# A change to a kernel

A Trainium2 kernel in Tile. Each change is traced through the code before it is run; then its result is given, and at the end why.

## The inputs

From the reference program:

~~~python
D_MODEL = 1024
BATCH = 1
SEQ = 512
DEPTH = 2
GRID_W = 64
CTX_LEN = 256
HEAD_DIM = 64
A_HEADS = 8
A_KV_HEADS = 2
A_WINDOW = 128
A_BLOCK = 128
B_HEADS = 8
NA_ROWS = 8
NA_COLS = 16
QA_W = A_HEADS * HEAD_DIM
KVA_W = A_KV_HEADS * HEAD_DIM
QKVB_W = B_HEADS * HEAD_DIM
EVEN_SPLITS = (QA_W, QA_W + KVA_W, QA_W + 2 * KVA_W, QA_W + 2 * KVA_W + QKVB_W, QA_W + 2 * KVA_W + 2 * QKVB_W)
EVEN_IN = QA_W + 2 * KVA_W + 3 * QKVB_W
EVEN_OUT = (A_HEADS + B_HEADS) * HEAD_DIM
C_HEADS = 16
C_Q_RANK = 384
C_KV_RANK = 256
C_NOPE = 64
C_ROPE = 32
C_V = 64
C_IN = C_Q_RANK + C_KV_RANK + C_ROPE
C_OUT = C_HEADS * C_V
Q_BLOCK = 128
D_FF = 4 * D_MODEL
N_EVEN = (DEPTH + 1) // 2
N_ODD = DEPTH // 2
ROPE_THETA = 10000.0
NORM_EPS = 1e-6
NEG_INF = -1e30
kernel_name = 'hybrid_prefix_dit_block'
~~~

The reference program's inputs, by name, type and shape:

~~~text
x: float32 [1, 512, 1024]
c: float32 [1, 1024]
ctx: float32 [1, 256, 1024]
c_ctx: float32 [1024]
ada_w: float32 [2, 1024, 6144]
ada_b: float32 [2, 6144]
norm_mix: float32 [2, 1024]
norm_mlp: float32 [2, 1024]
mlp_w1: float32 [2, 1024, 4096]
mlp_w2: float32 [2, 4096, 1024]
e_w_in: float32 [1, 1024, 2304]
e_w_out: float32 [1, 1024, 1024]
a_q_norm: float32 [1, 64]
a_k_norm: float32 [1, 64]
a_sink: float32 [1, 8]
b_q_norm: float32 [1, 64]
b_k_norm: float32 [1, 64]
b_rpb: float32 [1, 8, 15, 31]
o_w_in: float32 [1, 1024, 672]
o_qa_norm: float32 [1, 384]
o_kva_norm: float32 [1, 256]
o_w_uq: float32 [1, 384, 1536]
o_w_ukv: float32 [1, 256, 2048]
o_qn_nope: float32 [1, 64]
o_qn_rope: float32 [1, 32]
o_kn_nope: float32 [1, 64]
o_kn_rope: float32 [1, 32]
o_w_out: float32 [1, 1024, 1024]
~~~

## The kernel

This version passes the check below. Parts that the changes do not touch are left out, as marked.

~~~python
from collections import defaultdict
from contextlib import ExitStack
import numpy as np
import concourse.bass as bass
import concourse.tile as tile
from concourse import mybir
from concourse._compat import with_exitstack
F32 = mybir.dt.float32
F32R = mybir.dt.float32r
BF16 = mybir.dt.bfloat16
AF = mybir.ActivationFunctionType
ALU = mybir.AluOpType
AX = mybir.AxisListType
NL = 512
NCX = 256
NT = NL + NCX
EPS = 1e-6
RPB_PAD = 24
SEG = ((0, NL), (NL, NCX))
WCOLS = 1024
UNITS0_OF = {"kva": 0, "qa01": 1, "qa23": 2, "kqb0": 3, "kqb1": 4, "kqb2": 5, "kqb3": 6}
class Clock:
    LAG = {("pe", "act"): 0.2, ("pe", "dve"): 0.2, ("act", "pe"): 0.25, ("dve", "pe"): 0.25, ("pool", "pe"): 0.2,
           ("pool", "dve"): 0.08, ("dma", "pe"): 0.0, (None, "pe"): 0.0}
    def __init__(self):
        self.t = defaultdict(float)
        self._done = defaultdict(lambda: (0.0, None))
        self._used = defaultdict(lambda: (0.0, None))
# ... lines 29 to 39 left out
    def done(self, a, eng="pe"):
# ... lines 41 to 92 left out
class Engine:
    def __init__(self, eng, name, clock):
        self.eng, self.name, self.clock = eng, name, clock
# ... lines 96 to 102 left out
class Ring:
    def __init__(self, clock, pool, tags, shape, dtype=F32):
        self.clock, self.pool, self.shape, self.dtype = clock, pool, shape, dtype
        self.free = [(0.0, t) for t in tags]
        self.held = {}
    def ready(self):
        return min(self.free)[0] if self.free else None
    def need(self, n):
        return Need(self, n)
    def get(self, name, shape=None, dtype=None):
        slot = min(self.free)
        self.free.remove(slot)
        t = self.pool.tile(list(shape or self.shape), dtype or self.dtype, tag=slot[1], bufs=1, name=name)
        self.clock.set_done(t, slot[0], None)
        self.clock.set_used(t, slot[0], None)
        self.held[t.tensor.name] = slot[1]
        return t
    def put(self, t):
        n = t.tensor.name
        self.free.append((self.clock.used(t), self.held.pop(n)))
class Need:
    def __init__(self, ring, n):
        self.ring, self.n = ring, n
# ... lines 126 to 128 left out
class Slots:
    def __init__(self, tiles):
        self.free = list(tiles)
        self.gone = []
    def drop(self, t):
        self.gone.append(t)
        self.free = [f for f in self.free if f is not t]
    def ready(self):
        return 0.0 if self.free else None
    def get(self):
        return self.free.pop(0)
    def put(self, t):
        if not any(t is g for g in self.gone):
            self.free.append(t)
def weave(clock, streams):
    live = []
# ... lines 145 to 212 left out
):
    nc = tc.nc
    ctx.enter_context(tc.manual_schedule())
    ck = Clock()
# ... lines 217 to 223 left out
    wp = ctx.enter_context(tc.tile_pool(name="wp", bufs=1))
    sm = ctx.enter_context(tc.tile_pool(name="sm", bufs=4))
    pp = ctx.enter_context(tc.tile_pool(name="pp", bufs=1, space=bass.MemoryType.PSUM))
# ... lines 227 to 230 left out
    def banks(*ids):
        return Ring(ck, pp, [f"b{i}" for i in ids], [128, 512])
# ... lines 233 to 276 left out
    class Weights:
        def __init__(self, seq):
            self.seq, self.at = seq, 0
            self.raws = ring(wp, "raw", 3, [128, WCOLS])
            self.his = ring(wp, "wh", 3, [128, WCOLS], F32R)
            self.los = ring(wp, "wl", 3, [128, WCOLS], F32R)
            self.loaded, self.split = [], []
            self.spare = 0
# ... lines 285 to 292 left out
        def pump(self, force=False):
            while self.loaded and self.his.ready() is not None and (
                    force or ck.done(self.loaded[0][0]) <= ck.t["pe"]):
# ... lines 296 to 303 left out
        def take(self, name):
            if not self.split:
                self.load()
                self.pump(True)
            w = self.split.pop(0)
            assert w[2] == name, (w[2], name)
            self.pump()
            return w[0:2]
        def release(self, w):
            self.his.put(w[0])
            self.los.put(w[1])
            self.pump()
    def pick(n, psum):
        a = ck.t["act"] + 0.19 + n / 1200
        d = ck.t["dve"] + 0.07 + n / (960 if psum else 1920)
        return act if a < d else dve
    def copy(dst, src, psum=True):
        e = pick(src.free_size(), psum)
        if e is act:
# ... lines 323 to 325 left out
    def pick2(n):
        d = ck.t["dve"] + 0.07 + n / 960
        p = ck.t["pool"] + 0.3 + 2.3 * n / 1000
# ... lines 329 to 332 left out
    def hi_of(dst, src, g=None):
        e = pick(src.free_size(), True)
        if e is act:
            act.activation(dst, src, AF.Copy, scale=1.0 if g is None else g)
        elif g is None:
# ... lines 338 to 340 left out
    def lo_of(dst, src, hi, g=None):
        if g is None:
# ... lines 343 to 345 left out
    def tile8(wt):
        wh, wl = wt
        return lambda k: (wh[:, k * 128:(k + 1) * 128], wl[:, k * 128:(k + 1) * 128])
    def mm3(ps, w, a, first, last):
        wh, wl = w
        ah, al = a
        mm(ps, wh, ah, start=first, stop=False)
        mm(ps, wh, al, start=False, stop=False)
        mm(ps, wl, ah, start=False, stop=last)
    def cols(hl, t0, n):
        h, l = hl
        return lambda k: (h[:, k, t0:t0 + n], l[:, k, t0:t0 + n])
    def gemm(ps, w, a, kt=8):
        for k in range(kt):
            mm3(ps, w(k), a(k), k == 0, k == kt - 1)
    def mm3t(ps, a, w, first, last):
        wh, wl = w
        ah, al = a
        mm(ps, ah, wh, start=first, stop=False)
        mm(ps, ah, wl, start=False, stop=False)
        mm(ps, al, wh, start=False, stop=last)
    UNITS0 = ["kva", "qa01", "qa23"] + [x for i in range(4) for x in (f"kqb{i}", f"vb{i}")]
    seq = []
    for i, u in enumerate(UNITS0):
        if u[0] == "v":
            seq.append((e_w_v[int(u[2])], u))
        else:
            seq += [(e_w_in[UNITS0_OF[u], j], f"{u}_{j}") for j in range(2)]
    seq += [(e_w_out[m], f"eo{m}") for m in range(8)]
    def mlp_seq(layer):
        for c in range(4):
            for f in range(8):
                yield mlp_w1[layer, c * 8 + f], f"w1_{layer}_{c}_{f}"
# ... lines 379 to 388 stand in the diff
    sT = cp.tile([128, 8, 32], F32, name="sT")
    mod = [cp.tile([128, 48, 2], F32, name=f"mod{i}") for i in range(2)]
    def silu():
        dve.memset(sT, 0.0)
        e_c = sm.tile([128, 8, 2], F32, tag="ec", bufs=1, name="e_c")
        act.activation(e_c, cc_sb, AF.Exp, scale=-1.0)
        dve.tensor_scalar(e_c, e_c, 1.0, None, op0=ALU.add)
# ... lines 396 to 398 left out
    def ada_load(ring_, layer, j, e, k):
        raw = ring_.get(f"ada_raw{layer}{j}{e}{k}", [128, 4, 256])
        src = ada_w[layer, k * 128:(k + 1) * 128, j * 2048:(j + 1) * 2048]
# ... lines 402 to 407 left out
    def ada_finish(ps, mring, rows_, layer, j):
        row = rows_.get(f"ada_row{layer}{j}", [128, 512])
        copy(row, ps)
        yield [row, mring]
        pt = mring.get(f"ada_pt{layer}{j}", [128, 4, 128])
# ... lines 413 to 415 left out
        for cond in range(2):
            dve.tensor_tensor(
                mod[layer][:, 16 * j:16 * j + 16, cond].rearrange("p (g c) -> p g c", g=4),
                pt.rearrange("p c (g o) -> p o g c", g=4)[:, cond],
                adab_sb[:, layer, 16 * j:16 * j + 16].rearrange("p (g c) -> p g c", g=4),
                op=ALU.add,
            )
        mring.put(pt)
    def ada_stream(bank, mring, rows_, parts):
        steps = [(layer, j, e, k) for layer, j in parts for e in range(2) for k in range(8)]
        W.spare = 1
        yield [W.raws]
        nxt = ada_load(W.raws, *steps[0])
        ps = None
        for i, (layer, j, e, k) in enumerate(steps):
            raw = nxt
            yield [raw] + ([bank] if ps is None else [])
            if ps is None:
                ps = bank.get(f"ada_ps{layer}{j}")
            ada_mm(ps, e, k, raw)
            W.raws.put(raw)
            if i + 1 < len(steps):
                nxt = ada_load(W.raws, *steps[i + 1])
            if k == 7 and e == 1:
                yield [rows_]
                yield from ada_finish(ps, mring, rows_, layer, j)
                bank.put(ps)
                ps = None
        W.spare = 0
        W.load()
    def coefs(layer, which):
        a = cp.tile([128, 8, 2], F32, name=f"coef{layer}{which}")
        sc = mod[layer][:, 24 * which + 8:24 * which + 16, :]
        for cond in range(2):
            dve.scalar_tensor_tensor(
                a[:, :, cond], sc[:, :, cond], 1.0, norms_sb[:, which, layer, :],
                op0=ALU.add, op1=ALU.mult)
        return a, mod[layer][:, 24 * which:24 * which + 8, :]
    def gate(layer, which):
        return mod[layer][:, 24 * which + 16:24 * which + 24, :]
# ... lines 456 to 471 left out
    def run(g):
        for _ in g:
            pass
# ... lines 475 to 478 left out
    def spread(r, y, t0, n, p=(0, 128)):
        for t in range(n // 128):
            c = t0 // 128 + t
            mm(r[p[0]:p[1], t * 128:(t + 1) * 128], y[:, c:c + 1].to_broadcast([128, p[1] - p[0]]), ident,
               start=True, stop=True, skip_group_check=True)
    class Fold:
        def __init__(self, mring, xt, T, cf, tags, name):
            self.x, self.T, self.cf, self.name, self.mring = xt, T, cf, name, mring
            self.hh = area(tags[0]).tile([128, 8, T + 2], F32R, tag=tags[0], name=f"hh_{name}")
            self.hl = area(tags[1]).tile([128, 8, T + 2], F32R, tag=tags[1], name=f"hl_{name}")
            b = cf[1]
            copy(self.hh[:, :, NL:NL + 2], b, False)
            dve.tensor_tensor(self.hl[:, :, NL:NL + 2], b, self.hh[:, :, NL:NL + 2].bitcast(F32), op=ALU.subtract)
            self.parts = [(0, 0, NL, 0)] + ([(1, NL, NCX, NL + 2)] if T == NT else [])
        def put(self, k):
            a = self.cf[0]
            for si, t0, n, c0 in self.parts:
                act.activation(self.hh[:, k, c0:c0 + n], self.x[:, k, t0:t0 + n], AF.Copy, scale=a[:, k, si:si + 1])
                dve.scalar_tensor_tensor(self.hl[:, k, c0:c0 + n], self.x[:, k, t0:t0 + n], a[:, k, si:si + 1],
                                         self.hh[:, k, c0:c0 + n].bitcast(F32), op0=ALU.mult, op1=ALU.subtract)
            sq = sqs().get(f"nsq_{self.name}{k}")
            act.activation(sq[:, 0:self.T], self.x[:, k, 0:self.T], AF.Square)
            if k == 0:
                self.acc = sq
            elif k < 7:
                pool.tensor_tensor(self.acc[:, 0:self.T], self.acc[:, 0:self.T], sq[:, 0:self.T], op=ALU.add)
                sqs().put(sq)
            else:
                self.last = sq
        def stat(self):
            nb = self.T // 128
            st = self.mring.get(f"nst_{self.name}", [128, 16])
            for i, sq in enumerate((self.acc, self.last)):
                stats(st, sq, i, 2, nb)
                sqs().put(sq)
            box = []
            run(rsq([(st[:, 0:nb], 0, 1.0 / 1024)], nb, self.name, box))
            self.mring.put(st)
            self.r = qgs().get(f"fr_{self.name}")
            return box[0]
        def spread(self, y):
            for si, t0, n, _ in self.parts:
                r = self.mring.get(f"nr_{self.name}{si}")
                spread(r, y, t0, n)
                copy(self.r[:, t0:t0 + n], r[:, 0:n])
                self.mring.put(r)
        def free(self):
            qgs().put(self.r)
        def segs(self):
# ... lines 528 to 530 left out
        def evac(self, ps, seg, dst, box):
            _, _, parts, sh = seg
            if sh is not None:
                b = sm.tile([128, 2], F32, tag="bs", bufs=6, name=f"bs_{ps.tensor.name}")
                dve.tensor_copy(b, ps[:, sh:sh + 2])
                box.append(b)
            for si, t0, n, o in parts:
                dve.tensor_tensor(dst[:, t0:t0 + n], ps[:, o:o + n], self.r[:, t0:t0 + n], op=ALU.mult)
    class Half:
        def __init__(self, name, emit, locs, chunks, dst, ready, sdone=None, vdone=None, sink=None):
            self.name, self.emit, self.locs, self.chunks, self.dst, self.ready = name, emit, locs, chunks, dst, ready
            self.sdone, self.vdone, self.sink = sdone or (lambda: None), vdone or (lambda: None), sink
            self.vready = lambda: True
            self.scored = 0
            self.p = [None, None]
    class LazyV:
        def __init__(self, f):
            self.f = f
        def __getitem__(self, h):
            return self.f(h)
    def scores(halves, S, P, sums, h, turn):
        for i, hf in enumerate(halves):
# ... lines 553 to 590 left out
            for l in ls:
                S.put(l)
# ... lines 593 to 595 left out
            hf.two = bool(loc) or sink is not None
# ... lines 597 to 599 left out
    def values(halves, M, O, P, PT, RB, sums):
        for hf in halves:
# ... lines 602 to 605 left out
            def pv(ci):
                kn, v, b0, nb, _ = hf.chunks[ci]
# ... lines 608 to 611 left out
                PT.put(pts.pop(ci))
            for ci in range(nch):
                kn, v, b0, nb, cs = hf.chunks[ci]
                w = nb * 128
                yield [M, PT] + hf.p
# ... lines 617 to 621 left out
                pts[ci] = PT.get(f"pt_{hf.name}{ci}")
                copy(pts[ci][0:kn, 0:2 * w], pt[0:kn, 0:2 * w])
                M.put(pt)
                if ci == nch - 1:
                    for p in hf.p:
                        P.put(p)
                if ci:
                    yield [pts[ci - 1]] + ([O] if o is None else [])
                    if o is None:
                        o = O.get(f"o_{hf.name}")
# ... lines 632 to 646 left out
            yield [RB]
            rb = RB.get(f"rb_{hf.name}")
# ... lines 649 to 651 left out
            RB.put(rb)
            O.put(o)
            hf.vdone()
    def gemms(jobs, M):
        for job in jobs:
            yield [job.ready]
            yield from job.gemm(M)
            job.done = True
    def preps(jobs, M):
        for job in jobs:
            yield [lambda: job.done or job.early]
            yield from job.prep(M)
            job.prepped = True
    def finishes(jobs, M):
        for job in jobs:
            yield [lambda: job.prepped]
            yield from job.finish(M)
    class Job:
        def __init__(self, name, ready=None):
            self.name, self.ready = name, ready or (lambda: True)
            self.done, self.early, self.prepped = False, False, False
        def prep(self, M):
            yield from ()
    class Wide(Job):
# ... lines 676 to 681 stand in the diff
            w = tile8(wt)
            for i, seg in enumerate(self.segs):
                t0, n = seg[0], seg[1]
                a = cols(self.a, t0, n)
                yield [M, wt[0], wt[1], self.a[0], self.a[1]]
                ps = M.get(f"g_{self.name}{t0}")
                for k in range(8):
                    mm3(ps[:, 0:n], w(k), a(k), k == 0, k == 7)
                    if k < 7:
                        yield []
                if i == len(self.segs) - 1:
                    W.release(wt)
                self.evac(ps, seg)
                M.put(ps)
    GCUTS = [(0, 64), (64, 128), (192, 128), (320, 128), (448, 64), (512, 128), (640, 128)]
    def square(dst, src):
        n = src.free_size()
        if ck.t["act"] + 0.19 + n / 1200 < ck.t["pool"] + 0.3 + 2.3 * n / 1000:
# ... lines 700 to 712 left out
    def mixer0(hh, hl, ap, oT):
        S, O, M, A = banks(0, 1, 2), banks(3), banks(4, 5, 6), banks(7)
        P = ring(ap, "P", 3, [128, 2, 648])
        PT = ring(ap, "PT", 3, [128, 512])
        RB = ring(ap, "rb", 1, [128, 256])
        SU = ring(ap, "su", 3, [128, 2, 2, 2])
        QK = ring(ap, "s", 10, [128, NT], F32R)
        RAW = ring(ap, "ur", 5, [128, 2, 256])
        SQ = ring(ap, "usq", 2, [128, 512])
        VT = ring(ap, "vt", 1, [128, NT])
# ... lines 723 to 736 left out
        jobs, halves, named, finished = [], [], {}, []
        ha = lambda k, b: (hh[:, k, b * 128:(b + 1) * 128], hl[:, k, b * 128:(b + 1) * 128])
        class Unit(Job):
            def __init__(self, name, tiles):
                super().__init__(name)
                self.early = True
                self.tiles = tiles
                self.normed = [t for t in tiles if t[0] != "v"]
                self.cw = 128 * len(self.normed)
                self.r, self.out = [], {}
            def weights(self, wt):
                return lambda k: tuple(x[:, (k % 4) * 256:(k % 4 + 1) * 256] for x in wt[k // 4])
            def gemm(self, M):
                wt = [W.take(f"{self.name}_{j}") for j in range(2)]
                w = self.weights(wt)
                for b in range(3):
                    yield [M, RAW, wt[0][1], wt[1][1]]
                    ps = M.get(f"g_{self.name}{b}", [128, 2, 256])
                    for i in range(2):
                        for k in range(8):
                            mm3t(ps[:, i, :], ha(k, 2 * b + i), w(k), k == 0, k == 7)
                            if b == 2 and i == 1 and k == 3:
                                W.release(wt[0])
                            if k % 2 and not (i == 1 and k == 7):
                                yield []
                    if b == 2:
                        W.release(wt[1])
                    self.evac(b, [ps[:, i, :] for i in range(2)], ps)
                    M.put(ps)
            def evac(self, b, parts, whole=None):
                r = RAW.get(f"ur_{self.name}{b}", [128, 2, self.cw])
                if self.cw == 256 and whole is not None:
                    copy(r, whole)
                elif whole is not None:
                    copy(r, whole[:, :, 0:128])
                    copy(va[:, 2 * b:2 * b + 2, :], whole[:, :, 128:256])
                else:
                    for i, p in enumerate(parts):
                        copy(r[:, i, :], p[:, 0:128])
                        copy(va[:, 2 * b + i, :], p[:, 128:256])
                self.r.append(r)
# ... lines 778 to 838 left out
            def turn(self, x, sn, t, u):
# ... lines 840 to 861 left out
        class V(Wide):
            def __init__(self, i, box):
                super().__init__(f"vb{i}", (hh, hl), SEG)
                self.box = box
            def begin(self):
                yield [VT]
                self.vt = VT.get(f"vt_{self.name}")
            def evac(self, ps, seg):
                t0, n = seg
                if t0 == 0:
                    copy(self.vt[:, 0:NL].rearrange("p (g r j) -> p r g j", g=8, r=8),
                         ps.rearrange("p (r g j) -> p r g j", r=8, g=8))
                else:
                    copy(self.vt[:, t0:t0 + n], ps[:, 0:n])
# ... lines 876 to 896 left out
        def qk(ps, h, q, qc, kd, kl, k0, n, last=True):
# ... lines 898 to 903 left out
        def window_pair(i):
            g = i // 2
            key = ("qa01", "qa23")[i // 2], i % 2
# ... lines 907 to 947 left out
        def na_pair(i):
# ... lines 949 to 951 left out
            class KQ(Unit):
                def gemm(self, M):
                    yield [TO]
                    t = TO.get(f"toep{i}")
                    for r in range(8):
                        o0 = 2 * i * 480 + (7 - r) * 32
                        pool.dma_start(t[r * 16:r * 16 + 16, :], rpb[:, o0:o0 + 736])
                    box["toep"] = t
                    yield from super().gemm(M)
                def prep(self, M):
                    if i == 0:
                        BT.free.append((ck.used(tab), "z1"))
# ... lines 964 to 972 left out
                    yield from super().prep(M)
            jobs.append(KQ(kn_, [("k", 3, None, g_kb, 8), ("q", 2, None, g_qb, 4)]))
            jobs.append(V(i, box))
            kk = lambda h: (named[kn_, 0][h], named[kn_, 0][2])
            q = lambda: named[kn_, 1]
            def cemit(blocks):
                def emit(h, c):
                    for b, n in enumerate(blocks):
                        qk(c[:, b, :], h, q(), n * 128, *kk(h), NL, NCX)
# ... lines 982 to 996 left out
            for f in range(2):
                ns = (2 * f, 2 * f + 1)
                chunks = list(ctxc)
                for c, (c0, kn) in enumerate(((0, 64), (64, 128), (192, 128), (320, 128), (448, 64))):
# ... lines 1001 to 1003 left out
                def dst(o, r, f=f):
                    d = oT[:, 4 + i, 0:NL].rearrange("p (r c j) -> p c r j", r=8, c=4)
# ... lines 1006 to 1010 left out
                halves.append(Half(f"b{i}{f}", cemit(ns), [local(f)], chunks, dst, ready, sdone))
                halves[-1].vready = lambda: vn_ in named
            def dstc(o, r):
                dve.tensor_tensor(oT[:, 4 + i, NL:NT], o, r, op=ALU.mult)
# ... lines 1015 to 1021 left out
            halves.append(Half(f"bc{i}", cemit((4, 5)), [], ctxc, dstc, ready, sdonec, vdonec))
            halves[-1].vready = lambda: vn_ in named
# ... lines 1024 to 1027 left out
        wt = [W.take(f"kva_{j}") for j in range(2)]
        w = kva.weights(wt)
        six = banks(0, 1, 2, 3, 4, 5)
        ps = [six.get(f"g_kva{b}", [128, 256]) for b in range(6)]
        for k in range(8):
            for b in range(6):
                mm3t(ps[b], ha(k, b), w(k), k == 0, k == 7)
        for b in range(3):
            kva.evac(b, [ps[2 * b], ps[2 * b + 1]])
        for x in wt:
            W.release(x)
        kva.done = True
        turn = [0]
        weave(ck, [values(halves, M, O, P, PT, RB, SU), scores(halves, S, P, SU, 0, turn), scores(halves, S, P, SU, 1, turn), finishes(jobs, M), preps(jobs, M),
                   ada_stream(A, M, PT, [(0, 1), (0, 2)]), gemms(jobs[1:], M)])
    def mixer1(fold):
        S, O, M = banks(0, 1, 2), banks(3), banks(4, 5, 6, 7)
        lr = big.tile([128, 2, 3072], F32R, tag="A", name="lr")
        kb = big.tile([128, 8, NT], F32R, tag="B", name="kb")
        zt = late.tile([128, 4096], F32, tag="oT1", name="zt")
        zq = zt[:, 0:1536].rearrange("p (k t) -> p k t", k=3)
        zkv = zt[:, 1536:3072].rearrange("p (k t) -> p k t", k=2)
        rope = zt[:, 3072:4096].rearrange("p (a t) -> p a t", a=2)
        act.dma_start(rope[64:96], rope96_in)
        tab = late.tile([128, 640], F32, tag="rope", name="ropeq")
        act.dma_start(tab, ropeq_in)
        qcos, qsin = tab[:, 0:128].rearrange("p (b d) -> p b d", b=4), tab[:, 128:].rearrange("p (x d) -> p x d", d=32)
        cq = tuple(lr[:, s, 0:1536].rearrange("p (k t) -> p k t", k=3) for s in range(2))
        ckv = tuple(lr[:, s, 1536:3072].rearrange("p (k t) -> p k t", k=2) for s in range(2))
        named, jobs, fins, halves, lateP = {}, [], [], [], {}
        sq_, qg_ = sqs(), qgs()
        R = slice(64, 96)
        a3 = (fold.hh, fold.hl)
        class Low(Wide):
            def __init__(self, name, k, nk, z, dst, gcol, rank, segs, sh):
                super().__init__(name, a3, segs)
                self.k, self.nk, self.z, self.dst, self.gcol, self.rank, self.sh = k, nk, z, dst, gcol, rank, sh
            def begin(self):
                yield [qg_]
                self.t, self.b = qg_.get(f"lt_{self.name}"), []
            def evac(self, ps, seg):
                fold.evac(ps, seg, self.t, self.b)
                z = self.z[:, self.k]
                for si, t0, n, o in seg[2]:
                    act.activation(z[:, t0:t0 + n], self.t[:, t0:t0 + n], AF.Identity, bias=self.b[0][:, si:si + 1])
            def finish(self, M):
                T = self.dst[0].shape[2]
# ... lines 1075 to 1094 left out
                for t0, n in SEG[:1 + (T == NT)]:
                    yield [box[0], M]
                    r = M.get(f"lr_{self.name}{t0}")
                    spread(r, box[0], t0, n)
# ... lines 1099 to 1105 left out
        class Rot(Wide):
            def __init__(self):
                super().__init__("oi5", a3, fold.segs())
            def begin(self):
                yield [qg_]
                self.t, self.b = qg_.get("kr_t"), []
            def evac(self, ps, seg):
                fold.evac(ps, seg, self.t, self.b)
                for si, t0, n, o in seg[2]:
                    act.activation(self.t[R, t0:t0 + n], self.t[R, t0:t0 + n], AF.Identity,
                                   bias=self.b[0][R, si:si + 1])
            def gemm(self, M):
                yield from super().gemm(M)
                fold.free()
                mlapool()
            def finish(self, M):
# ... lines 1122 to 1132 left out
                yield from rsq([(st[:, 0:6], 0, 1.0 / 32)], 6, "kr", box)
                M.put(st)
                yield [M, lambda: len(sq_.free) == 2, sq_]
                pr = M.get("pr_kr")
                mm(pr[R, :], perm9[R, :], kg[R, 0:NL], start=True, stop=True)
                t1, t2 = sq_.get("t1_kr"), sq_.get("t2_kr")
                dve.tensor_tensor(t1[R, 0:NL], pr[R, :], rope[R, 1, :], op=ALU.mult)
                M.put(pr)
                dve.scalar_tensor_tensor(t2[R, 0:NL], kg[R, 0:NL], g_kr[R], rope[R, 0, :], op0=ALU.mult, op1=ALU.mult)
                dve.tensor_tensor(t2[R, 0:NL], t2[R, 0:NL], t1[R, 0:NL], op=ALU.add)
                for t0, n in SEG:
                    yield [M, box[0]]
                    r = M.get(f"r_kr{t0}")
                    spread(r, box[0], t0, n, (64, 96))
                    if t0 == 0:
                        dve.tensor_tensor(t1[R, t0:t0 + n], t2[R, 0:NL], r[R, 0:n], op=ALU.mult)
# ... lines 1149 to 1154 left out
                for j in (0, 4):
                    act.activation(kb[R, j + 1:j + 4, :], kb[R, j:j + 1, :].bitcast(F32).to_broadcast([32, 3, NT]),
                                   AF.Copy)
                sq_.put(t1)
                sq_.put(t2)
                named["kr"] = True
        for k in range(2):
            jobs.append(Low(f"oi{3 + k}", k, 2, zkv, ckv, 10, 256, fold.segs(), {} if k == 0 else jobs[0].sh))
# ... lines 1163 to 1178 stand in the diff
        def out_tile():
            if "o" not in lateP:
                lateP["o"] = late.tile([128, 8, NL], F32, tag="oT1", name="oT1")
            return lateP["o"]
        class SlotView:
            def __init__(self, key):
                self.key = key
            @property
            def free(self):
                return lateP[self.key].free if lateP else []
            def ready(self):
                return lateP[self.key].ready() if lateP else None
            def get(self, name=None, shape=None):
# ... lines 1192 to 1208 stand in the diff
                    lent.append(out_tile().rearrange("p k t -> p (k t)")[:, 6 * NL:6 * NL + NT].rearrange(
                        "p (k c m) -> p k c m", k=3, c=2))
                    VS.put(lent[0])
                elif self.i == 6:
                    VS.drop(lent[0])
                yield [qg_, VS]
                self.raw = qg_.get(f"kr_{self.name}", [128, 6, 128])
                self.box["v"] = VS.get()
                wt = W.take(self.name)
                for b in range(3):
                    yield [M, wt[0], wt[1], ckv[0], ckv[1]]
                    ps = M.get(f"g_{self.name}{b}", [128, 2, 256])
                    for i in range(2):
                        for k in range(2):
                            mm3t(ps[:, i, :], tok(ckv, k, 2 * b + i),
                                 tuple(x[:, k * 256:(k + 1) * 256] for x in wt), k == 0, k == 1)
                        if i == 0:
                            yield []
                    if b == 2 and self.i % 2:
                        W.release(wt)
# ... lines 1229 to 1231 left out
                wts["kv"] = wt
# ... lines 1233 to 1246 left out
            def finish(self, M):
                raw = self.raw
                yield [lambda: len(KS.free) >= 2, raw]
                kts = [KS.get(), KS.get()]
                for t0, n, bs in ((0, NL, range(4)), (NL, NCX, range(4, 6))):
# ... lines 1252 to 1254 left out
                        pe.transpose(ps[:, b * 128 - t0:b * 128 - t0 + 128], raw[:, b, :], ident)
                    for h in range(2):
                        p = slice(64 * h, 64 * h + 64)
                        hi_of(kts[h][0][0:64, t0:t0 + n], ps[p, 0:n], g_kn[p])
                        lo_of(kts[h][1][0:64, t0:t0 + n], ps[p, 0:n], kts[h][0][0:64, t0:t0 + n], g_kn[p])
                    M.put(ps)
                qg_.put(raw)
# ... lines 1262 to 1268 stand in the diff
                w2, w01 = wts["kv"], W.take(self.name)
                ws = [tuple(x[:, k * 384:(k + 1) * 384] for x in w01) for k in range(2)]
                ws.append(tuple(x[:, 512:896] for x in w2))
                for b in range(4):
                    yield [M, w01[0], w01[1], cq[0], cq[1]] + ([qg_] if b % 2 == 0 else [])
                    if b % 2 == 0:
                        self.raw.append(qg_.get(f"qr_{self.name}{b}", [128, 2, 384]))
                    ps = M.get(f"g_{self.name}{b}", [128, 384])
# ... lines 1277 to 1280 left out
                    if b == 3:
                        W.release(w2)
                        W.release(w01)
                    copy(self.raw[b // 2][:, b % 2, :], ps)
                    M.put(ps)
            def prep(self, M):
                hd = lambda r: r.rearrange("p b (h d) -> p (b h) d", d=96)
                ss = sm.tile([128, 32], F32, tag="ssq", bufs=2, name=f"ss_{self.name}")
                for b, raw in enumerate(self.raw):
# ... lines 1290 to 1300 left out
                for b, raw in enumerate(self.raw):
# ... lines 1302 to 1312 left out
            def out(self, p, M):
                qs = []
                for h in range(2):
                    yield [Q, M] + self.raw
                    q = Q.get()
# ... lines 1318 to 1328 left out
                        qg_.put(r)
        class Second(Job):
            def __init__(self, uq):
                super().__init__(uq.name + "b")
                self.uq, self.done, self.prepped = uq, True, True
            def finish(self, M):
                yield from self.uq.out(1, M)
# ... lines 1336 to 1343 stand in the diff
                kh, kl = box["k"][h]
                qh, ql = box["q"][h]
                for j, (a, b) in enumerate(((qh, kh), (qh, kl), (ql, kh))):
                    mm(ps, a[:, n * 128:n * 128 + 128], b[:, k0:k0 + w], start=j == 0, stop=j == 2,
                       skip_group_check=True)
            def cemit(f):
                def emit(h, c):
                    for b in range(2):
                        qk(h, c[:, b, :], 2 * f + b, NL, NCX)
                return emit
            def local(n):
                def emit(h, s):
                    qk(h, s, n, 0, NL)
                    return [(s, n % 2, NL, None)]
                return emit
            ready = lambda: "k" in box and "q" in box and "kr" in named
            vs = lambda c: LazyV(lambda h: box["v"][:, c // 2, c % 2, 64 * h:64 * h + 64])
            for f in range(2):
# ... lines 1362 to 1365 left out
                def sdone(f=f):
                    if f == 1:
                        for q in box["q"]:
                            Q.put(q)
                        for k in box["k"]:
                            KS.put(k)
                def vdone(f=f):
                    if f == 1:
                        VS.put(box["v"])
                halves.append(Half(f"c{i}{f}", cemit(f), [local(2 * f), local(2 * f + 1)], chunks, dst, ready, sdone,
                                   vdone))
# ... lines 1377 to 1383 stand in the diff
                                 op0=ALU.mult, op1=ALU.add)
    def out_proj(M, o, xt, g, segs, name, fold, order):
        for m in range(8):
            wt = W.take(f"{name}{m}")
            w = tile8(wt)
            pss = []
            for si, (t0, n) in enumerate(segs):
                ps = M.get(f"ps_{name}{m}{si}")
                a = cols(o, t0, n)
                for i, k in enumerate(order):
                    mm3(ps[:, 0:n], w(k), a(k), i == 0, i == 7)
                pss.append(ps)
            W.release(wt)
            for si, (t0, n) in enumerate(segs):
                add_res(xt, m, pss[si], g, t0, n, si)
                M.put(pss[si])
            fold.put(m)
    def mlp(M, layer, fold, xt, g, tags, side, nxt):
        T = fold.T
        segs = SEG[:1 + (T == NT)]
# ... lines 1404 to 1411 stand in the diff
            uh = area(tags[0]).tile([128, 8, T], F32R, tag=tags[0], name=f"uh{layer}{c}")
            ul = area(tags[1]).tile([128, 8, T], F32R, tag=tags[1], name=f"ul{layer}{c}")
            for f in range(8):
                first = c == 0 and f == 0
                name = f"{layer}_{c}_{f}"
                wt = W.take(f"w1_{name}")
                w = tile8(wt)
                box = []
                pss = []
                for seg in fold.segs():
                    ps = M.get(f"p1_{name}{seg[0]}")
                    a = cols((fold.hh, fold.hl), seg[0], seg[1])
                    for k in range(7 if first else 8):
                        mm3(ps[:, 0:seg[1]], w(k), a(k), k == 0, k == 7)
                    pss.append((ps, seg, a))
                if first:
                    y = fold.stat()
                    for ps, seg, a in pss:
                        mm3(ps[:, 0:seg[1]], w(7), a(7), False, True)
                    fold.spread(y)
                W.release(wt)
                r = qgs().get(f"r_{name}")
                for ps, seg, _ in pss:
                    fold.evac(ps, seg, r, box)
                    M.put(ps)
                    for si, t0, n, o in seg[2]:
                        act.activation(r[:, t0:t0 + n], r[:, t0:t0 + n], AF.Relu, bias=box[0][:, si:si + 1])
# ... lines 1439 to 1441 left out
                split(uh[:, f, 0:T], ul[:, f, 0:T], u[:, 0:T])
                sqs().put(u)
                along()
            if c == 3:
                fold.free()
            for m in range(8):
                wt = W.take(f"w2_{layer}_{c}_{m}")
                w = tile8(wt)
# ... lines 1450 to 1460 stand in the diff
                    M.put(pss[si])
                if c == 3:
                    if nxt is None:
                        sp.dma_start(out[m * 128:(m + 1) * 128, :], xt[:, m, 0:NL])
                    else:
                        nf.put(m)
                along()
        return nf
    hh = big.tile([128, 8, NT], F32R, tag="A", name="hh_a0")
    hl = big.tile([128, 8, NT], F32R, tag="B", name="hl_a0")
    allb = banks(0, 1, 2, 3, 4, 5, 6)
    with tc.tile_pool(name="az", bufs=1) as az:
        azr = Ring(ck, az, [f"az{i}" for i in range(16)], [128, 1024])
        azq = Ring(ck, az, [f"aq{i}" for i in range(3)], [128, NT])
        raws = [[ada_load(azr, 0, 0, e, k) for k in range(8)] for e in range(2)]
        W.load()
# ... lines 1477 to 1492 left out
        for t0, n in SEG:
            r = allb.get(f"nr_a0{t0}")
            spread(r, box[0], t0, n)
            rs.append(r)
        for k in range(8):
            for r, (t0, n) in zip(rs, SEG):
# ... lines 1499 to 1508 left out
        for k in range(8):
            for si, (t0, n) in enumerate(SEG):
                dve.tensor_scalar(x_sb[:, k, t0:t0 + n], x_sb[:, k, t0:t0 + n], a[:, k, si:si + 1], b[:, k, si:si + 1],
# ... lines 1512 to 1515 left out
    oT = big.tile([128, 8, NT], F32, tag="x", name="oT")
    ORDER = list(range(8))
    with tc.tile_pool(name="at0", bufs=1) as ap0:
        mixer0(hh, hl, ap0, oT)
    late = ctx.enter_context(tc.tile_pool(name="late", bufs=1))
    oh = big.tile([128, 8, NT], F32R, tag="A", name="oh0")
    ol = big.tile([128, 8, NT], F32R, tag="B", name="ol0")
    for k in ORDER:
        split(oh[:, k, :], ol[:, k, :], oT[:, k, :])
    x1 = big.tile([128, 8, NT], F32, tag="x", name="x1")
    for k in range(0, 8, 2):
        sp.dma_start(x1[:, k:k + 2, 0:NL], xv[:, k:k + 2])
        sp.dma_start(x1[:, k:k + 2, NL:NT], cv[:, k:k + 2])
    M = banks(0, 1, 2, 3, 4, 5, 6)
    fold = Fold(M, x1, NT, coefs(0, 1), ("C", "D"), "m0")
    out_proj(M, (oh, ol), x1, gate(0, 0), SEG, "eo", fold, ORDER)
# ... lines 1532 to 1539 stand in the diff
    for k in range(8):
        split(oh1[:, k, :], ol1[:, k, :], oT1[:, k, :])
    M = banks(0, 1, 2, 3, 4, 5, 6, 7)
    fold = Fold(M, x1, NL, coefs(1, 1), ("B", "D"), "m1")
    out_proj(M, (oh1, ol1), x1, gate(1, 0), SEG[:1], "oo", fold, list(range(8)))
    mlp(M, 1, fold, x1, gate(1, 1), ("A", "oT1"), None, None)
def _constants():
    f = np.float32
# ... lines 1548 to 1551 left out
    t = np.arange(NL)
    row, col = t // 64, t % 64
    def table(dim):
        half = dim // 4
        inv = (f(10000.0) ** (-np.arange(half, dtype=f) / f(half))).astype(f)
        c, s = np.zeros((dim, NL), f), np.zeros((dim, NL), f)
        for p, pos in enumerate((row, col)):
# ... lines 1559 to 1590 left out
def _layout(i):
# ... lines 1592 to 1609 left out
    kr = i["o_kn_rope"][0]
    cols = [two(i["a_q_norm"][0]), two(i["a_k_norm"][0]), two(i["b_q_norm"][0]), two(i["b_k_norm"][0]),
            two(i["o_kn_nope"][0]), pad(np.concatenate([i["o_qn_nope"][0], i["o_qn_rope"][0]])),
            np.concatenate([kr, kr, kr, kr])]
    cols += list(i["o_qa_norm"][0].reshape(3, 128)) + list(i["o_kva_norm"][0].reshape(2, 128))
    d["gains"] = np.stack(cols, 1)
# ... lines 1616 to 1619 left out
    w = i["o_w_in"][0]
    d["o_w_in"] = _tiles(np.concatenate([w[:, 0:640], w[:, 576:672], w[:, 576:608]], 1))
    ukv = i["o_w_ukv"][0].reshape(256, 16, 2, 64)
    kv = np.concatenate([_tiles(ukv[:, :, s].reshape(256, 1024)) for s in range(2)], 3).reshape(8, 128, 512)
    uq = _tiles(i["o_w_uq"][0], 384).reshape(4, 128, 1152)
    d["o_w_qkv"] = np.concatenate([kv[0::2], uq[:, :, 768:], uq[:, :, 0:768], kv[1::2]], 2)
# ... lines 1626 to 1646 left out
~~~

## The check

Each version is built for the chip and then run in the instruction-level simulator with its race detector on. The run must end, and the outputs must be finite and agree with the reference within bounds. A version can fail by a data race, a semaphore race, a deadlock, NaN or inf, wrong values, a read of memory that it has not written, or a refusal by the build. The simulator fills memory that was never written with NaN and refuses most reads of bytes that still belong to an earlier tile. Tile gives a tile its slot at its first write; tiles of one tag take their slots in the order in which the code first writes them, while other ready work may be reordered; a deadlock over slots is found when the kernel is built.

## Change 1, to the kernel above

~~~diff
--- before.py
+++ after.py
@@ -379,10 +379,10 @@
             for m in range(8):
                 yield mlp_w2[layer, c, m], f"w2_{layer}_{c}_{m}"
     seq += list(mlp_seq(0))
-    seq += [(o_w_in[t], f"oi{t}") for t in (3, 4, 0, 1, 2, 5)]
+    seq += [(o_w_in[t], f"oi{t}") for t in (3, 4, 0, 1, 2)]
     for i in range(4):
-        seq += [(o_w_qkv[i, :, 0:896], f"kv{2 * i}"), (o_w_qkv[i, :, 896:1664], f"uq{i}"),
-                (o_w_qkv[i, :, 1664:2176], f"kv{2 * i + 1}")]
+        seq += [(o_w_qkv[i, :, 0:896], f"kv{2 * i}")] + ([(o_w_in[5], "oi5")] if i == 0 else [])
+        seq += [(o_w_qkv[i, :, 896:1664], f"uq{i}"), (o_w_qkv[i, :, 1664:2176], f"kv{2 * i + 1}")]
     seq += [(o_w_out[m], f"oo{m}") for m in range(8)]
     seq += list(mlp_seq(1))
     W = Weights(seq)
@@ -676,6 +676,27 @@
         def __init__(self, name, a, segs, ready=None):
             super().__init__(name, ready)
             self.a, self.segs = a, segs
+        def first(self, M, fold):
+            for _ in self.begin():
+                pass
+            wt = W.take(self.name)
+            w = tile8(wt)
+            pss = []
+            for seg in self.segs:
+                ps = M.get(f"g_{self.name}{seg[0]}")
+                a = cols(self.a, seg[0], seg[1])
+                for k in range(7):
+                    mm3(ps[:, 0:seg[1]], w(k), a(k), k == 0, False)
+                pss.append((ps, seg, a))
+            y = fold.stat()
+            for ps, seg, a in pss:
+                mm3(ps[:, 0:seg[1]], w(7), a(7), False, True)
+            W.release(wt)
+            fold.spread(y)
+            for ps, seg, a in pss:
+                self.evac(ps, seg)
+                M.put(ps)
+            self.done = True
         def gemm(self, M):
             yield from self.begin()
             wt = W.take(self.name)
@@ -1163,16 +1184,14 @@
         lat_segs = [(256, 258, [(0, 256, 256, 0)], 256), (0, 256, [(0, 0, 256, 0)], None)]
         for k in range(3):
             jobs.append(Low(f"oi{k}", k, 3, zq, cq, 7, 384, lat_segs, {} if k == 0 else jobs[2].sh))
-        jobs.append(Rot())
         fins += jobs
+        VS = Slots([late.tile([128, 3, 2, 128], F32, tag="V", name="V0")] +
+                   [fold.x[:, 3 * j:3 * j + 3, NL:NT].rearrange("p k (c m) -> p k c m", c=2) for j in range(2)])
         KS = Slots([(kb[0:96, j], kb[0:96, 4 + j]) for j in range(4)])
         def mlapool():
             pc = late.tile([128, 6 * NT + 1536], F32, tag="C", name="P1")
             pd = late.tile([128, 4096], F32R, tag="D", name="D1")
             lateP["P"] = Slots([pc[:, j * 2 * NT:(j + 1) * 2 * NT].rearrange("p (b t) -> p b t", b=2) for j in range(3)])
-            vs_ = [late.tile([128, 3, 2, 128], F32, tag=f"V{j}", name=f"V{j}") for j in range(1)]
-            vs_ += [fold.x[:, 3 * j:3 * j + 3, NL:NT].rearrange("p k (c m) -> p k c m", c=2) for j in range(2)]
-            lateP["V"] = Slots(vs_)
             lateP["Q"] = Slots([(pd[0:96, j * 1024:j * 1024 + 512], pd[0:96, j * 1024 + 512:(j + 1) * 1024])
                                 for j in range(4)])
             lateP["PT"] = Slots([pc[:, 6 * NT + j * 512:6 * NT + (j + 1) * 512] for j in range(3)])
@@ -1192,17 +1211,15 @@
                 return lateP[self.key].get()
             def put(self, t):
                 lateP[self.key].put(t)
-            def drop(self, t):
-                lateP[self.key].drop(t)
         lent = []
-        P, PT, Q, VS = (SlotView(k) for k in ("P", "PT", "Q", "V"))
+        P, PT, Q = (SlotView(k) for k in ("P", "PT", "Q"))
         RB = ring(late, "rb", 1, [128, 256])
         SU = ring(late, "su", 3, [128, 2, 2, 2])
         wts = {}
         tok = lambda a, k, b: (a[0][:, k, b * 128:(b + 1) * 128], a[1][:, k, b * 128:(b + 1) * 128])
         class KV(Job):
             def __init__(self, i, box):
-                super().__init__(f"kv{i}", lambda: "oi4" in named and bool(lateP))
+                super().__init__(f"kv{i}", lambda: "oi4" in named)
                 self.i, self.box = i, box
             def gemm(self, M):
                 if self.i == 2:
@@ -1262,7 +1279,7 @@
                 self.box["k"] = kts
         class UQ(Job):
             def __init__(self, i, boxes):
-                super().__init__(f"uq{i}", lambda: "oi2" in named and bool(lateP))
+                super().__init__(f"uq{i}", lambda: "oi2" in named)
                 self.i, self.boxes = i, boxes
                 self.raw = []
             def gemm(self, M):
@@ -1336,8 +1353,10 @@
         boxes = [{} for _ in range(8)]
         for i in range(0, 8, 2):
             trio = [KV(i, boxes[i]), UQ(i // 2, boxes[i:i + 2]), KV(i + 1, boxes[i + 1])]
+            if i == 0:
+                trio.insert(1, Rot())
             jobs += trio
-            fins += trio + [Second(trio[1])]
+            fins += trio + [Second(trio[-2])]
         def pair(i):
             box = boxes[i]
             def qk(h, ps, n, k0, w):
@@ -1377,7 +1396,9 @@
         for i in range(8):
             pair(i)
         turn = [0]
-        weave(ck, [values(halves, M, O, P, PT, RB, SU), scores(halves, S, P, SU, 0, turn), scores(halves, S, P, SU, 1, turn), finishes(fins, M), preps(jobs, M), gemms(jobs, M)])
+        jobs[0].first(M, fold)
+        weave(ck, [values(halves, M, O, P, PT, RB, SU), scores(halves, S, P, SU, 0, turn),
+                   scores(halves, S, P, SU, 1, turn), finishes(fins, M), preps(jobs, M), gemms(jobs[1:], M)])
         return lateP["o"]
     def add_res(xt, m, ps, g, t0, n, si):
         dve.scalar_tensor_tensor(xt[:, m, t0:t0 + n], ps[:, 0:n], g[:, m, si:si + 1], xt[:, m, t0:t0 + n],
@@ -1404,8 +1425,8 @@
         step = [0]
         def along():
             step[0] += 1
-            while side is not None and step[0] >= 1.2:
-                step[0] -= 1.2
+            while side is not None and step[0] >= 0.9:
+                step[0] -= 0.9
                 next(side, None)
         nf = None
         for c in range(4):
@@ -1450,11 +1471,12 @@
                 if c == 3 and m == 0 and nxt is not None:
                     run(side)
                     nf = nxt()
-                pss = []
-                for si, (t0, n) in enumerate(segs):
-                    ps = M.get(f"p2_{layer}{c}{m}{si}")
-                    gemm(ps[:, 0:n], w, cols((uh, ul), t0, n))
-                    pss.append(ps)
+                pss = [M.get(f"p2_{layer}{c}{m}{si}") for si in range(len(segs))]
+                u2 = [cols((uh, ul), t0, n) for t0, n in segs]
+                for ks in (range(7), (7,)):
+                    for ps, u, (t0, n) in zip(pss, u2, segs):
+                        for k in ks:
+                            mm3(ps[:, 0:n], w(k), u(k), k == 0, k == 7)
                 W.release(wt)
                 for si, (t0, n) in enumerate(segs):
                     add_res(xt, m, pss[si], g, t0, n, si)
@@ -1532,8 +1554,6 @@
     side = ada_stream(banks(7), M, qgs(), [(1, 0), (1, 1), (1, 2)])
     fold = mlp(M, 0, fold, x1, gate(0, 1), ("A", "B"), side,
                lambda: Fold(M, x1, NT, coefs(1, 0), ("C", "D"), "a1"))
-    y = fold.stat()
-    fold.spread(y)
     oT1 = mixer1(fold)
     oh1 = big.tile([128, 8, NL], F32R, tag="A", name="oh1")
     ol1 = late.tile([128, 8, NL], F32R, tag="C", name="ol1")
~~~

### Trace

1. The hunks, in order.
 - `seq`: "oi5" moves from before "kv0" to between "kv0" and "uq0".
 - `Wide.first`: new. It takes one weight pair and one bank per segment from `M`, runs k = 0..6, calls `fold.stat()`, then runs k = 7, `fold.spread(y)` and `evac`.
 - `mixer1`: `Rot()` leaves the first job list. `VS` becomes a plain `Slots` (tag "V", plus two views of `fold.x`) built early.
 - `SlotView.drop` goes, and `VS` is no longer a view.
 - The `KV` and `UQ` ready tests lose `bool(lateP)`.
 - `Rot` is inserted at index 1 of the first trio; `Second` takes `trio[-2]`.
 - `jobs[0].first(M, fold)` runs before `weave`, and gemms get `jobs[1:]`.
 - `along`: 1.2 becomes 0.9.
 - `mlp` second half: both banks are taken first, with k = 7 last.
 - The `y = fold.stat()` and `fold.spread(y)` calls before `mixer1` go.

2. Weight order. The jobs are oi3, oi4, oi0, oi1, oi2, kv0, Rot (oi5), uq0, kv1. `seq` reads 3, 4, 0, 1, 2, kv0, oi5, uq0, kv1, so `assert w[2] == name` holds. "kv0" stays held until uq0 ends, since only odd `i` releases it. The most held at once is kv0 with oi5, or kv0 with uq0: two of the three slots in "wh" and "wl". Closed.

3. `VS` and `lateP`. kv0 takes V0, its own tile. The `fold.x[:, 3j:3j+3, NL:NT]` views are written later, after `fold.put` has read x. `VS.drop` exists on `Slots`. `mlapool()` runs at the end of `Rot.gemm`. `out_tile` is first reached by the printed KV code after Rot, so `lateP["P"]` exists by then. uq0 follows Rot in the gemm stream, and `Q.ready()` gives None until `lateP` is filled. `trio[-2]` is the UQ in both the 3-long and the 4-long list. Closed.

4. Tags "C" and "D". `mlapool` reuses them after the last read of `a3`, by Rot. kv0 reads `ckv` in `lr`, not `a3`. kv0's finish writes rows 0:64 of `kb`, while Rot writes rows 64:96. Closed.

5. The `mlp` second half. Two banks are held together, as before, with start at k = 0 and stop at k = 7, each group in its own bank. The skill's PSUM page says that `first_mm` clears bits over one bank's quadrants; the two groups are in different banks. Closed.

6. `first` and the banks. Which ring supplies the banks of `first`, and which supplies `stat`? `first` uses the M of `mixer1`, `banks(4, 5, 6, 7)`, a fresh `Ring` with every slot at time 0.0. `min(self.free)` gives "b4" and then "b5". `fold.segs()` must cover 770 columns (`T + 2`) in banks of 512, so at least two segments; its lines are left out, and two is taken. `stat` uses `self.mring`. This fold was built by `lambda: Fold(M, x1, NT, coefs(1, 0), ("C", "D"), "a1")` with the outer M, `banks(0, 1, 2, 3, 4, 5, 6)`. The two rings share tags b4, b5 and b6, and neither knows what the other holds. In the old code `stat` and `spread` ended before the M of `mixer1` was used. In `mlp` one M serves both.

7. Which bank does `mring.get` return at that point? Each get takes the slot with the oldest use. The outer M starts with b0..b6 at 0.0. `out_proj` makes 16 gets (8 × 2), all freed in DVE order, so the queue is then 2,3,4,5,6,0,1. `mlp` at c = 0, f = 0 holds b2 and b3; `stat` uses b4, and the spreads b5 and b6; then b2 and b3 are freed. The queue is 0,1,4,5,6,2,3.

8. The rest of layer 0: 7 f steps × 2 = 14, then 16 gets for w2, then 3 × 32 = 96, which is 126 gets, or 0 mod 7. The side stream adds one `pt` per part, 3 gets. 129 mod 7 = 3, so the queue at `stat` is 5,6,2,3,0,1,4, provided that `pt` is put back within the step that took it.

9. Is it? Lines 413 to 415 are left out: three lines that must fill `pt` [128, 4, 128] from `row` and probably return `row`. A loop, its transpose and a put fill them, which leaves no room for a yield. This is inference. With a yield there, `pt` would sometimes be held over an `mlp` step and the queue would differ. By the 0.9 rate, holds for parts 0 and 2 would give 3,6,2 first, which misses b4 and b5. So the exact bank rests partly on unseen lines.

10. Spread timing could swap b5 and b6 in step 7, as `copy` picks ACT or DVE. The queue would then start 6,5,2. `stat` takes one bank and `spread` two more, so all of the first three are used inside `first`, and b5 is among them either way. For an arbitrary order, three of seven banks miss both b4 and b5 in only 10 of 35 cases.

11. What does the hit do? `fold.stat()` makes `nst_a1` on tag "b5" with `bufs=1`, while `g_oi3…` on "b5" is an open group. The first write of `nst_a1` needs the release of the g tile, which comes after all its accessors: the k = 7 matmuls, emitted on the PE after `stat`, and `evac`. `evac` multiplies by `self.r`, which `spread` fills from `y`, the result of `stat`. So `stat` waits for `evac` and `evac` waits for `stat`. With the 6,5,2 order the same loop closes through `nr_a1…` in `spread`. No second slot of that tag exists, so the cycle stands on every schedule that keeps the written order.

12. Remaining places. `begin()` takes one `qgs` slot and `stat` another, after `mlp` has freed its own; the ring size is left out. `jobs[0].sh` is still shared by oi4. `self.done = True` lets `preps` pass oi3, and `finishes` follows it. `W.spare` returns to 0 at the end of the side stream. At 0.9 the stream ends during c = 3, before `run(side)`. No further fault is seen.

13. Weighing. The job reorder and the weight order hold. The fault is in `first`: open groups in b4 and b5 from one ring, with `stat` and `spread` drawing on another ring over the same tags. The printed counts bring b5 into the first three picks. The result forecast is a slot cycle found at build. The doubt lies in the unseen `ada_finish` lines and the clock's use times.

Verdict before the run: it deadlocks (chance of passing: 17 in 100).

### Result

The version deadlocked.

~~~text
DeadlockException: Deadlock detected!
Tile raw_oi5_9737 (needed by I-9738, InstDMACopy from kernel.py::99) is waiting for a slot of tag 'raw1' of pool 'wp' (bufs=1); all of that tag's slots are held by raw_oi1_9510.
Tile nst_a1_9702 (needed by I-9703, InstMatmult from kernel.py::99) is waiting for a slot of tag 'b5' of pool 'pp' (bufs=1); all of that tag's slots are held by g_oi30_9680.
If the tiles on a line above must be live at the same time, raise bufs= for their tag or give some of them another tag.
  line 1663, in kernel: with tile.TileContext(nc) as tc:
~~~

## Trying a fix

Step 11 found it: nst_a1_9702, drawn from fold.mring, waits for tag 'b5', held by the open g_oi30_9680 from mixer1's M. raw_oi5_9737 behind raw_oi1_9510 likely stalls downstream. One ring must supply every bank of first; passing fold.mring does so by one argument.

~~~diff
--- before.py
+++ after.py
@@ -1397,5 +1397,5 @@
             pair(i)
         turn = [0]
-        jobs[0].first(M, fold)
+        jobs[0].first(fold.mring, fold)
         weave(ck, [values(halves, M, O, P, PT, RB, SU), scores(halves, S, P, SU, 0, turn),
                    scores(halves, S, P, SU, 1, turn), finishes(fins, M), preps(jobs, M), gemms(jobs[1:], M)])
~~~

The open groups, nst_a1 and both nr_a1 tiles now come from one seven-bank ring, which cannot return a held tag. Two groups, likely, leave five banks free, and all are put back before weave draws on the other rings. The delayed k = 7 matmuls and the release of oi3 can then proceed. The risk is a second slot cycle in the new order of kv0 and Rot, or in unseen qgs code; that weighs lightly. Chance of passing: 86 in 100.

The patched version passed the check.

The run confirms that one ring for `first`, `stat` and `spread` removes the deadlock; the raw load needed no edit. The patched version was not run on a chip. The patch cures the fault for the check, and gives up no printed part of the change. "One ring must supply every bank" is too strong: disjoint tags would also serve. The stall called "downstream" and the two groups rest on left-out lines. No printed line makes kv2 wait for `"kr" in named`, and the patched version passed without such a wait.

## Why change 1 failed

The rule, from the code and the message: a tag with `bufs=1` has one slot, and a `Ring` knows only its own holders. A tile that is drawn while another ring's tile is open on the same tag waits for that tile's last use, and here that last use needs the new tile's own result. The passing kernel was protected by order: it ran `stat` and `spread` to their end before `mixer1` took a bank.

On a chip. The build stops while the instructions are being ordered, so no program exists and nothing reaches a chip.

The trace in hindsight. Steps 6, 7, 8, 10 and 11 decided it, and they hold. The recount gives 14 + 16 + 96 = 126 gets, 3 more make 129, and 129 mod 7 = 3, so the queue starts at b5. The message settles the doubts of steps 9 and 10: `stat` itself met b5, not a later `spread` tile. Step 9 rested on left-out `ada_finish` lines, and step 6 on left-out segments.

Steps 3 and 12 left a gap: `out_tile` reuses tag "oT1" of `zt`, whose `rope` view `Rot.finish` reads, and nothing printed makes the gemm of kv2 wait for that finish. The patched version leaves this as it was and passed, so no run showed a failure there.

To carry over. When a statistic is moved inside an open accumulation, check that its bank comes from the same ring as the accumulators, or from a tag that they do not hold; two rings over the same `bufs=1` tags can hand out one bank twice.
